# A change to a kernel

A Trainium2 kernel in raw Bass. Each change is traced through the code before it is run; then its result is given, and at the end why.

## The inputs

From the reference program:

~~~python
D_MODEL = 2048
BATCH = 1
SEQ = 256
DEPTH = 4
N_MIXERS = 4
N_SSD = (DEPTH + 3) // 4
N_FOX = (DEPTH + 2) // 4
N_MLA = (DEPTH + 1) // 4
N_S5 = DEPTH // 4
ALPHA = (2.0 * DEPTH) ** 0.25
BETA = (8.0 * DEPTH) ** -0.25
LN_EPS = 1e-5
RMS_EPS = 1e-6
Q_BLOCK = 128
SSD_EXPAND = 2
SSD_D_INNER = SSD_EXPAND * D_MODEL
SSD_HEADDIM = 64
SSD_HEADS = SSD_D_INNER // SSD_HEADDIM
SSD_GROUPS = 8
SSD_STATE = 128
SSD_CONV = 4
SSD_CHUNK = 128
SSD_CONV_DIM = SSD_D_INNER + 2 * SSD_GROUPS * SSD_STATE
SSD_IN_DIM = SSD_D_INNER + SSD_CONV_DIM + SSD_HEADS
DT_PROJ_SCALE = 0.1
FOX_HEADS = 16
FOX_HEAD_DIM = D_MODEL // FOX_HEADS
FOX_WIDTH = FOX_HEADS * FOX_HEAD_DIM
FOX_IN_DIM = 4 * FOX_WIDTH + FOX_HEADS
FGATE_PROJ_SCALE = 0.1
MLA_HEADS = 16
MLA_Q_RANK = 512
MLA_KV_RANK = 512
MLA_NOPE = 128
MLA_ROPE = 64
MLA_V = 128
MLA_WIDTH = MLA_HEADS * MLA_V
MLA_IN_DIM = MLA_Q_RANK + MLA_KV_RANK + MLA_ROPE + MLA_WIDTH
ROPE_BASE = 10000.0
S5_WIDTH = D_MODEL
S5_GROUP = 16
def setup_inputs(seed=0):
    out = dict(first_inputs(seed))
    for name, value in second_inputs(seed + 1).items():
        if name != "x":
            out[name + "_2"] = value
    return out
def setup_inputs(seed=0):
    import zlib
    import numpy as np
    out = dict(_drawn_inputs(seed))
    spreads = {}
    factors = {'ssd_conv_b': 5.59,
     'ssd_norm_w': 8.0,
     'mla_q_norm': 8.0,
     'mla_kv_norm': 8.0,
     's5_lambda_re': 64.0,
     's5_lambda_im': 64.0,
     's5_log_step': 64.0,
     's5_b_re': 64.0,
     's5_b_im': 64.0,
     's5_c_re': 64.0,
     's5_c_im': 64.0,
     's5_d': 6.666,
     's5_w_glu': 2.892,
     's5_b_glu': 8.0,
     'g_mix_2': 3.149,
     'diff_lambda_2': 4.531,
     'diff_subln_2': 5.566,
     'g_cross_2': 8.0,
     'g_mem_2': 8.0,
     'g_ffn_2': 4.094,
     'conv_b_2': 28.654,
     'g_final_2': 7.703}
    for name, (base, spread) in spreads.items():
        noise = np.random.default_rng([zlib.crc32(name.encode()), seed]).standard_normal(out[name].shape)
        drawn = base * np.exp(spread * noise) if base else spread * noise
        out[name] = jnp.asarray(drawn.astype(out[name].dtype))
    for name, factor in factors.items():
        out[name] = (out[name] * factor).astype(out[name].dtype)
    return out
~~~

## The kernel

This version passes the check below. Parts that the changes do not touch are left out, as marked.

~~~python
from contextlib import ExitStack
import numpy as np
import concourse.bass as bass
from concourse import mybir
F32 = mybir.dt.float32
F32R = mybir.dt.float32r
I32 = mybir.dt.int32
ACT = mybir.ActivationFunctionType
ALU = mybir.AluOpType
AX = mybir.AxisListType
P = 128
T = 256
TT = T // P
D = 2048
KC = D // P
N = 512
# ... lines 17 to 21 left out
LN_EPS, RMS_EPS = 1e-5, 1e-6
# ... lines 23 to 32 left out
CKV_SLOT = S5_SLOT + 64
# ... lines 34 to 37 left out
def weight_stream(w):
# ... lines 39 to 50 left out
    def columns(m, *ranges, rows=D):
        for r in range(0, rows, 4 * P):
            put(*[(m, r, 4, c, n) for c, n in ranges])
    def rows(m, r, k):
        for c in range(0, D, N):
# ... lines 56 to 73 left out
    for b in range(5):
        for h in range(4 * b, min(4 * b + 4, FOX_HEADS)):
            columns(w["fox_w_in"], *[(i * D + h * P, P) for i in range(4)])
            if h == 0:
                narrow(w["fox_w_in"][:, 4 * D:])
# ... lines 79 to 119 left out
    for r in range(0, D, 4 * P):
# ... lines 121 to 181 left out
    add = np.zeros((16, 512), np.float32)
# ... lines 183 to 186 left out
def arrays(w):
    w = {k: np.asarray(v) for k, v in w.items()}
    one = {k: v[0] if v.ndim > 1 and v.shape[0] == 1 else v for k, v in w.items()}
    def cols(m):
        return np.ascontiguousarray(m.reshape(-1, P).T)
    con, hot, add = shape_constants()
    taps = np.concatenate([one["ssd_conv_w"], one["ssd_conv_b"][None]]).reshape(5, 48, P).transpose(2, 0, 1)
    ff = np.concatenate([one["conv_w_2"], one["conv_b_2"][None]]).reshape(4, 44, P).transpose(2, 0, 1)
    return {
# ... lines 196 to 211 left out
        "s5_b": np.stack([one[k].reshape(64, P, 16).transpose(1, 0, 2).reshape(P, 1024)
                          for k in ("s5_b_re", "s5_b_im")], 1).reshape(P, D),
        "s5_c": np.stack([one[k].transpose(0, 2, 1).reshape(64, P, 16).transpose(1, 0, 2).reshape(P, 1024)
                          for k in ("s5_c_re", "s5_c_im")], 1).reshape(P, D),
# ... lines 216 to 236 left out
def wait(engine, sem, at, k=0):
# ... lines 238 to 261 left out
def program(nc, a, keep):
    def sb(name, shape, dt=F32, within=keep):
        return within.enter_context(nc.sbuf_tensor(name, shape, dt))
    def sem(name):
        return keep.enter_context(nc.semaphore(name))
    acc = sb("acc", [P, TT, D])
# ... lines 268 to 272 left out
    gain = sb("gain", [P, D])
    offs = sb("offs", [P, D])
# ... lines 275 to 284 left out
    mstats = sb("mstats", [P, TT, 4, 6])
    mv = sb("mv", [P, TT, 2])
    powin = sb("powin", [P, 4])
# ... lines 288 to 296 left out
    with ExitStack() as s:
        src = sb("src", [P, TT, D], within=s)
# ... lines 299 to 326 left out
    with ExitStack() as s:
        nat = sb("nat", [P, 2, TT, N], within=s)
# ... lines 329 to 333 left out
        probT = sb("probT", [P, 512], within=s)
# ... lines 335 to 367 left out
        with ExitStack() as s2:
            toep = sb("toep", [P, 16, 384], within=s2)
            with ExitStack() as s3:
                rows2 = sb("rows2", [P, D], within=s3)
                rhot = sb("rhot", [48, N], within=s3)
                rvec = sb("rvec", [MIX_HEADS, N], within=s3)
                rtab = sb("rtab", [48, 16], within=s3)
            memk = sb("memk", [P, MEM_HEADS, T], within=s2)
            memv = small[:, :, :].rearrange("p (t c) n -> p t (c n)", t=TT)
            toep_row = toep[:, :, :].rearrange("p h t -> p (h t)")
            cprob = toep_row[:, 0:D].rearrange("p (h q k) -> p h q k", h=MEM_HEADS, q=TT)
            cprobT = toep_row[:, D:2 * D].rearrange("p (h n) -> p h n", h=MEM_HEADS)
            cmax = sb("cmax", [P, MEM_HEADS, TT], within=s2)
            csum = sb("csum", [P, MEM_HEADS, TT], within=s2)
            lrow = sb("lrow", [P, 4, 64], within=s2)
            lprod = sb("lprod", [P, 2, 64], within=s2)
            lam = sb("lam", [P, 4], within=s2)
            subg = sb("subg", [P, 1], within=s2)
            knat = sb("knat", [P, TT, N], within=s2)
    memory = (offs, rows2)
    with ExitStack() as s:
        uy5 = sb("uy5", [P, KC + 1, T], within=s)
        z5 = sb("z5", [P, KC, T], within=s)
        bs5 = sb("bs5", [P, 2, 4, 4, 32], within=s)
        cs5 = sb("cs5", [P, 2, 4, 5, 32], within=s)
        wb5 = sb("wb5", [P, 2, 4, P], within=s)
        bg5 = sb("bg5", [P, KC], within=s)
        halfpi = sb("halfpi", [P, 16], within=s)
        pows5 = sb("pows5", [P, 2, 5, 2, 64], within=s)
        w5 = sb("w5", [P, 4, T], within=s)
        trig5 = sb("trig5", [P, 2, T], within=s)
        co5 = sb("co5", [P, 2, 64], within=s)
        d5 = sb("d5", [P, 64], within=s)
        spare = small[:, :, :].rearrange("p c n -> p (c n)")
        par5 = spare[:, 0:192].rearrange("p (a t) -> p a t", a=3)
        tmp5 = spare[:, 192:704].rearrange("p (a t) -> p a t", a=8)
        q5 = bs5[:, :, :, :, :].rearrange("p x j s i -> p (x j) (s i)").rearrange("p (k b) t -> p k (b t)", b=2)
        tz5 = cs5[:, :, :, :, :].rearrange("p x j n i -> p (x j n i)")[:, 0:4 * T].rearrange("p (k t) -> p k t", k=4)
        b5 = gain[:, :].rearrange("p (c t i) -> p c t i", c=2, i=16)
        c5 = offs[:, :].rearrange("p (c t i) -> p c t i", c=2, i=16)
        q4 = small[:, :, :].rearrange("p c n -> p (c n)").rearrange("p (a t) -> p a t", a=4)
    with ExitStack() as s:
        natg = sb("natg", [P, TT, N], within=s)
        natu = sb("natu", [P, TT, N], within=s)
        gc = sb("gc", [P, 4, T], within=s)
        tg = sb("tg", [P, 4, T], within=s)
        hh = sb("hh", [P, 4, T], within=s)
        fw = sb("fw", [P, 4, 44], within=s)
        fwg = sb("fwg", [P, 4, 4], within=s)
    banks = keep.enter_context(nc.psum_tensor("banks", [P, 8, N], F32))
    bank = [banks[:, i, :] for i in range(8)]
    pairs = [(bank[0], bank[1]), (bank[2], bank[3])]
    COPIES = 32
    acs_dram = nc.dram_tensor("acs_scratch", [SSD_HEADS, T], F32, kind="Internal").ap()
    cum_dram = nc.dram_tensor("cum_scratch", [FOX_HEADS, T], F32, kind="Internal").ap()
    turns_dram = nc.dram_tensor("turns_scratch", [16, P, T], F32, kind="Internal").ap()
    rvec_dram = nc.dram_tensor("rvec_scratch", [COPIES, MIX_HEADS, N], F32, kind="Internal").ap()
    raw_loaded = [sem(f"raw_loaded{i}") for i in range(RAWS)]
    hi_ready = sem("hi_ready")
    lo_ready = sem("lo_ready")
    slots_used = sem("slots_used")
    free = [sem("pair0_free"), sem("pair1_free")]
    params_loaded = sem("params_loaded")
    ident_loaded = sem("ident_loaded")
    x_loaded = [sem(f"x_loaded{tt}") for tt in range(TT)]
    norm_loaded = sem("norm_loaded")
    src_ready = sem("src_ready")
    xt_done = sem("xt_done")
# ... lines 436 to 441 stand in the diff
    act_done = sem("act_done")
    pe_asked = sem("pe_asked")
    kpeT_done = sem("kpeT_done")
    nat_ready = sem("nat_ready")
    head_nat = sem("head_nat")
    lat_done = sem("lat_done")
    lath_ready = sem("lath_ready")
    latl_ready = sem("latl_ready")
    dt_asked = sem("dt_asked")
    dt_exp = sem("dt_exp")
    dt_rows = sem("dt_rows")
    dt_turned = sem("dt_turned")
    dt_ready = sem("dt_ready")
    gate_rows = sem("gate_rows")
    cum_done = sem("cum_done")
    cum_stored = sem("cum_stored")
    cumk_loaded = sem("cumk_loaded")
    kpe_rows = sem("kpe_rows")
    kpe_turned = sem("kpe_turned")
    out_stored = sem("out_stored")
    turned = sem("turned")
    conv_ready = sem("conv_ready")
    tanh_ready = sem("tanh_ready")
    x_silu = sem("x_silu")
    back_done = sem("back_done")
    bnat_ready = sem("bnat_ready")
    xdt_ready = sem("xdt_ready")
    cb_done = sem("cb_done")
    cb_ready = sem("cb_ready")
    acs_stored = sem("acs_stored")
    arow_loaded = sem("arow_loaded")
    seg_ready = sem("seg_ready")
    decay_ready = sem("decay_ready")
    m_ready = sem("m_ready")
    ydiag_done = sem("ydiag_done")
    y_read = sem("y_read")
    state_done = sem("state_done")
    state_ready = sem("state_ready")
    yoff_done = sem("yoff_done")
    gated = sem("gated")
    squared = sem("squared")
    normed = sem("normed")
    yt_done = sem("yt_done")
    yh_ready = sem("yh_ready")
    yl_ready = sem("yl_ready")
    qkT_done = sem("qkT_done")
    qkT_ready = sem("qkT_ready")
    scores_done = sem("scores_done")
    logits_ready = sem("logits_ready")
    probs_ready = sem("probs_ready")
    mixed_ready = sem("mixed_ready")
    probT_done = sem("probT_done")
    probT_ready = sem("probT_ready")
    pv_done = sem("pv_done")
    head_ready = sem("head_ready")
    headT_done = sem("headT_done")
    headh_ready = sem("headh_ready")
    headl_ready = sem("headl_ready")
    rope_ready = sem("rope_ready")
    rvec_ready = sem("rvec_ready")
    rvec_stored = sem("rvec_stored")
    toep_loaded = sem("toep_loaded")
    par_loaded = sem("par_loaded")
    step_ready = sem("step_ready")
    theta_ready = sem("theta_ready")
    sines_ready = sem("sines_ready")
    norm5_ready = sem("norm5_ready")
    s5_loaded = sem("s5_loaded")
# ... lines 510 to 589 left out
    def first_lows(pool, slot, r):
        pool.wait_ge(src_ready, 4 * (r - 1) + 2)
        for n in range(slot, slot + (1 if slot == S5_SLOT else 2)):
# ... lines 593 to 607 left out
        wl = WL[:, place, 0:chunks * width].rearrange("p (k n) -> p k n", k=chunks)
        lo, hi = cols or (0, width)
        for k in only or range(chunks):
            for tt in tts:
                out = pairs[pair][tt][:, lo:hi]
                at = slice(tt * P, tt * P + P)
                start, stop = first and k == 0, last and k == chunks - 1
                nc.tensor.matmul(out, xh[:, k0 + k, at], wh[:, k, lo:hi], start=start, stop=False)
                nc.tensor.matmul(out, xh[:, k0 + k, at], wl[:, k, lo:hi], start=False, stop=False)
                ins = nc.tensor.matmul(out, xl[:, k0 + k, at], wh[:, k, lo:hi], start=False, stop=stop)
        if done:
            ins.then_inc(slots_used, 1)
    def products_across(pe, n, pair, s, ks=range(4)):
        wait(pe, lo_ready, n, 1)
        place = n.first % PARTS
        wh = WH[:, place, :].rearrange("p (k n) -> p k n", k=4)
        wl = WL[:, place, :].rearrange("p (k n) -> p k n", k=4)
        for k in ks:
            for c in range(4):
                out = banks[:, 2 * pair + c // 2, (c % 2) * T:(c % 2) * T + T]
                at = slice(c * P, c * P + P)
                start, stop = s == 0 and k == 0 and c % 2 == 0, s == 3 and k == 3 and c % 2 == 1
                nc.tensor.matmul(out, wh[:, k, at], XH[:, 4 * s + k, :], start=start, stop=False)
                nc.tensor.matmul(out, wl[:, k, at], XH[:, 4 * s + k, :], start=False, stop=False)
                ins = nc.tensor.matmul(out, wh[:, k, at], XL[:, 4 * s + k, :], start=False, stop=stop)
        if ks[-1] == 3:
            ins.then_inc(slots_used, 1)
    def out_products_of(pe, claims, n, c, pair, chunks=4, first=0):
        wait(pe, free[pair], claims.claim(pair))
        products(pe, n.plus(c), chunks, N, pair, True, True, YH, YL, k0=first)
    def begin_half(pe, claims, slot, chunks, begun, c, upto):
        if begun[c] == 0 and c % 2 == 0:
            wait(pe, free[c // 2], claims.claim(c // 2))
        half_products(pe, At(slot + c), chunks, bank[c][:, :], 0, range(begun[c], upto))
        begun[c] = upto
    def last_products(pe, claims, slot, i, source, chunks=4, begun=(0, 0, 0, 0)):
        for tt in range(TT):
            for c in range(4):
                if c % 2 == 0 and (tt or not begun[c]):
                    wait(pe, free[c // 2], claims.claim(c // 2))
                rest = range(0 if tt else begun[c], chunks)
                half_products(pe, At(slot + c), chunks, bank[c][:, :], tt, rest).then_inc(slots_used if tt else half_done, 1)
                if tt == 1 and c == 2 and i is not None:
                    turn_groups(pe, i, source, 0, 2)
        if i is not None:
            turn_groups(pe, i, source, 2, 4)
    def half_products(pe, n, chunks, out, tt, ks):
        wait(pe, lo_ready, n, 1)
        place = n.first % PARTS
        wh = WH[:, place, 0:chunks * N].rearrange("p (k n) -> p k n", k=chunks)
        wl = WL[:, place, 0:chunks * N].rearrange("p (k n) -> p k n", k=chunks)
        at = slice(tt * P, tt * P + P)
        for k in ks:
            nc.tensor.matmul(out, YH[:, k, at], wh[:, k, :], start=k == 0, stop=False)
            nc.tensor.matmul(out, YH[:, k, at], wl[:, k, :], start=False, stop=False)
            ins = nc.tensor.matmul(out, YL[:, k, at], wh[:, k, :], start=False, stop=k == chunks - 1)
        return ins
    def first_products(pe, claims, n, width, pair, i, source):
        wait(pe, free[pair], claims.claim(pair))
        for s in range(2):
            pe.wait_ge(xl_ready, 8 * i + s + 1)
            products(pe, n.plus(s), 4, width, pair, s == 0, False, k0=4 * s, tts=(0,), done=False)
        turn_groups(pe, i, source, 4, 6)
        for s in range(2):
            pe.wait_ge(xl_ready, 8 * i + 4 + s + 1)
            products(pe, n.plus(s), 4, width, pair, s == 0, False, k0=4 * s, tts=(1,))
            turn_groups(pe, i, source, 6 + s, 7 + s)
        pe.wait_ge(xl_ready, 8 * i + 7)
# ... lines 676 to 682 stand in the diff
        else:
            dve.wait_ge(slots_used, slot + c + 1)
        at = acc[:, tt, c * N:c * N + N]
# ... lines 686 to 693 stand in the diff
        for tt in range(TT):
            at = acc[:, tt, c * N:c * N + N]
            ins = nc.vector.tensor_tensor(at, at, pairs[pair][tt][:, :], ALU.add)
        ins.then_inc(free[pair], 1)
    def evacuate(act, dst, pair, n, width=N):
        wait(act, slots_used, n, 1)
        for tt in range(TT):
            ins = nc.scalar.activation(dst[:, tt, 0:width], pairs[pair][tt][:, 0:width], ACT.Copy)
        ins.then_inc(free[pair], 1)
    asked = {"act": 0, "pe": 0, "pow": 0}
    served_pe, served_act, served_pool = [0], [0], [0]
    def ask(kind):
        asked[kind] += 1
        return asked[kind]
    def narrow_products(pe, n, out):
        wait(pe, lo_ready, n, 1)
        place = n.first % PARTS
        wh = WH[:, place, :].rearrange("p (k n) -> p k n", k=KC)
        wl = WL[:, place, :].rearrange("p (k n) -> p k n", k=KC)
        for k in range(KC):
            nc.tensor.matmul(out, wh[:, k, :], XH[:, k, :], start=k == 0, stop=False)
            nc.tensor.matmul(out, wl[:, k, :], XH[:, k, :], start=False, stop=False)
            ins = nc.tensor.matmul(out, wh[:, k, :], XL[:, k, :], start=False, stop=k == KC - 1)
        ins.then_inc(slots_used, 1)
    def turn_groups(pe, i, source, lo, hi):
        for q in range(lo, hi):
            tt, c = q // 4, 4 * (q % 4)
            if i == 0:
                pe.wait_ge(x_loaded[tt], 16)
                pe.wait_ge(ident_loaded, 16)
            else:
                pe.wait_ge(src_ready, 4 * turn_after[i] + 2 * tt + c // 8 + 1)
            wait(pe, xl_ready, 8 * i + q - 3)
            for k in range(4):
                ins = nc.tensor.transpose(bank[4 + q % 4][:, k * P:k * P + P],
                                          rows_of(source, tt, slice((c + k) * P, (c + k + 1) * P)), ident)
            ins.then_inc(xt_done, 1)
    def turn_high(act, i, lo=0, hi=8):
        for q in range(lo, hi):
            tt, c = q // 4, 4 * (q % 4)
            if i == 5:
                act.wait_ge(slots_used, CKV_SLOT + 2 * (q % 4) + 2)
            act.wait_ge(xt_done, 8 * i + q + 1)
            nc.scalar.activation(XH[:, c:c + 4, tt * P:tt * P + P],
                                 bank[4 + q % 4][:, :].rearrange("p (k t) -> p k t", k=4), ACT.Copy).then_inc(xh_ready, 1)
    def turn_low(dve, i, lo=0, hi=8):
        for q in range(lo, hi):
            tt, c = q // 4, 4 * (q % 4)
            dve.wait_ge(xh_ready, 8 * i + q + 1)
            at = (slice(None), slice(c, c + 4), slice(tt * P, tt * P + P))
            nc.vector.tensor_tensor(XL[at], bank[4 + q % 4][:, :].rearrange("p (k t) -> p k t", k=4),
                                    XH[at].bitcast(F32), ALU.subtract).then_inc(xl_ready, 1)
    def scale_residual(dve):
        for tt in range(TT):
            nc.vector.tensor_scalar(acc[:, tt, :], acc[:, tt, :], ALPHA, None, ALU.mult)
        dve.drain()
    turn_after = {0: 0, 1: 0, 2: 1, 3: 2, 4: 3, 5: 5, 6: 6, 7: 7}
    HALVES = [(tt, slice(h * D // 2, (h + 1) * D // 2)) for tt in range(TT) for h in range(2)]
    def statistics(dve, source, c):
# ... lines 753 to 769 stand in the diff
            dve.wait_ge(lo_ready, slot + 3 + LEAD)
            split_low(dve, At(slot + 3 + LEAD))
# ... lines 772 to 783 stand in the diff
        split_high(act, At(slot + 3 + LEAD))
        if i is not None:
            turn_high(act, i, 4, 6)
            split_high(act, At(slot + 4 + LEAD), True)
            turn_high(act, i, 6, 8)
    def aggregate(dve, tt, of=stats):
        dve.drain()
        nc.vector.bn_aggr(mv[:, tt, :], of[:, tt, :, :].rearrange("p c s -> p (c s)"))
        dve.drain()
    def layer_norm(r):
        def norm(dve, tt):
            aggregate(dve, tt)
            nc.vector.tensor_scalar(powin[:, tt:tt + 1], mv[:, tt, 1:2], LN_EPS, None, ALU.add).then_inc(pow_asked, 1)
            dve.wait_ge(norm_loaded, norm_count[r])
            halves = [at for t, at in HALVES if t == tt]
            for at in halves:
                nc.vector.scalar_tensor_tensor(acc[:, tt, at], acc[:, tt, at], mv[:, tt, 0:1], gain[:, at],
                                               ALU.subtract, ALU.mult)
            dve.drain()
            dve.wait_ge(pow_done, ask("pow"))
            for at in halves:
                nc.vector.scalar_tensor_tensor(acc[:, tt, at], acc[:, tt, at], powout[:, tt:tt + 1], offs[:, at],
                                               ALU.mult, ALU.add).then_inc(src_ready, 1)
        return norm
    def rows_of(x, tt, at):
# ... lines 809 to 820 stand in the diff
                if t == tt:
                    nc.vector.scalar_tensor_tensor(rows_of(target, tt, at), rows_of(source, tt, at), powout[:, one],
                                                   gain[:, at], ALU.mult, ALU.mult).then_inc(src_ready, 1)
        return norm
    def power(pool, count, lo=0, hi=TT):
        wait(pool, pow_asked, count)
        nc.gpsimd.tensor_tensor(powout[:, lo:hi], powin[:, lo:hi], con[:, C_NHALF:C_NHALF + hi - lo],
                                ALU.pow).then_inc(pow_done, 1)
    def norm_powers(pool, slot=None, r=None):
        for tt in range(TT):
            served_pool[0] += 1
            power(pool, served_pool[0], tt, tt + 1)
            if tt == 0 and slot is not None:
                first_lows(pool, slot, r)
    LAYER_NORMS = (1, 2, 3, 5)
    norm_count = {}
    loads = 0
    for r in range(1, 10):
        loads += 32 if r in LAYER_NORMS else 16
        norm_count[r] = loads
    def load_norm(pool, r):
        if r > 1:
            pool.wait_ge(src_ready, 4 * (r - 1))
        pool.dma_start(gain[:, :], a["gains"][r - 1, :].partition_broadcast(P)).then_inc(norm_loaded, 16)
        if r in LAYER_NORMS:
            pool.dma_start(offs[:, :], a["ln_b"][LAYER_NORMS.index(r), :].partition_broadcast(P)).then_inc(norm_loaded, 16)
    def ssd_tensor(pe, claims):
        def turn_rows():
            pe.wait_ge(dt_rows, 1)
            for i, rows in enumerate((dtT, acsT, eaT)):
                for c in range(TT):
                    at = (i * TT + c) * 64
                    ins = nc.tensor.transpose(bank[6][:, at:at + 64], rows[:, c * P:c * P + P], ident[0:64, 0:64])
            ins.then_inc(dt_turned, 1)
        def turn_out(g):
            wait(pe, normed, g, 1)
            for k in range(4):
                for tt in range(TT):
                    ins = nc.tensor.transpose(bank[6 + k // 2][:, (k % 2) * T + tt * P:(k % 2) * T + tt * P + P],
                                              yn[:, tt, k * P:k * P + P], ident)
            ins.then_inc(yt_done, 1)
        def diagonal(g, c):
            wait(pe, m_ready, g.times(4), 2 * c + 2)
            wait(pe, xdt_ready, g, 1)
            if c == 1:
                wait(pe, state_ready, g, 1)
            for e in range(E8):
                ins = nc.tensor.matmul(bank[4 + c][:, e * 64:e * 64 + 64], em[:, c, e, :],
                                       xdt[:, c, e * 64:e * 64 + 64], start=True, stop=True)
            ins.then_inc(ydiag_done, 1)
        def group(g, n, first, last):
            if not first:
                turn_out(g.plus(-1))
            wait(pe, free[1], claims.claim(1))
            for s in range(4):
                products(pe, n.plus(s), 4, N, 1, s == 0, s == 3, k0=4 * s)
            if first:
                turn_rows()
            wait(pe, free[0], claims.claim(0))
            products(pe, n.plus(4), 4, N, 0, True, False)
            wait(pe, nat_ready, g.times(2), 1)
            wait(pe, y_read, g.times(3))
            if first:
                pe.wait_ge(dt_ready, 1)
            else:
                wait(pe, yl_ready, g)
            for k in range(6):
                for tt in range(TT):
                    source = natx[:, tt, k * P:k * P + P] if k < 4 else natbc[:, tt, (k - 4) * P:(k - 3) * P]
# ... lines 890 to 925 left out
        first_products(pe, claims, At(0), 256, 0, 0, acc)
# ... lines 927 to 935 left out
        last_products(pe, claims, FOX_SLOT - 4, 1, acc)
    def ssd_scalar(act):
# ... lines 938 to 957 left out
        def group(g, n, first, last):
# ... lines 959 to 996 left out
            for tt in range(TT):
                ins = nc.scalar.activation(tz[:, tt, :], yn[:, tt, :], ACT.Square, accum_out=ss[:, tt:tt + 1])
# ... lines 999 to 1016 left out
        last_splits(act, FOX_SLOT - 4, 1)
# ... lines 1018 to 1021 left out
    def ssd_vector(dve):
# ... lines 1023 to 1086 left out
        def group(g, n, first, last):
# ... lines 1088 to 1185 left out
            nc.vector.tensor_scalar(powin[:, 0:TT], ss[:, :], 1.0 / (4 * N), RMS_EPS, ALU.mult,
                                    ALU.add).then_inc(pow_asked, 1)
# ... lines 1188 to 1203 left out
        last_out(dve, FOX_SLOT - 4, 1, layer_norm(1))
# ... lines 1205 to 1223 left out
    MLA_HEAD, MIX_HEAD, CROSS_HEAD = 16, 32, 48
# ... lines 1225 to 1231 left out
    def turn_qk(pe, m, p, kind):
# ... lines 1233 to 1237 left out
        for j, at in enumerate((0, K_AT[kind])):
            for tt in range(TT):
                ins = nc.tensor.transpose(bank[4][:, j * T + tt * P:j * T + tt * P + P],
                                          nat[:, p, tt, at:at + P], ident)
# ... lines 1242 to 1268 left out
    def values(pe, m, p, kind):
        wait(pe, probT_ready, m, 1)
        wait(pe, headl_ready, m)
        v = [nat[:, p, tt, V_AT[kind]:V_AT[kind] + P] for tt in range(TT)]
        nc.tensor.matmul(bank[7][:, 0:P], probT[:, 0:P], v[0], start=True, stop=True)
        nc.tensor.matmul(bank[7][:, P:T], probT[:, P:2 * P], v[0], start=True, stop=False)
        nc.tensor.matmul(bank[7][:, P:T], probT[:, 2 * P:3 * P], v[1], start=False, stop=True).then_inc(pv_done, 1)
    def turn_head(pe, m):
        wait(pe, head_ready, m, 1)
        for tt in range(TT):
            ins = nc.tensor.transpose(bank[7][:, T + tt * P:T + tt * P + P], yh[:, tt, :], ident)
        ins.then_inc(headT_done, 1)
    def head_to_sbuf(act, m, p, pair, n, kind):
        wait(act, slots_used, n, 1)
        wait(act, head_ready, m, -1)
        for tt in range(TT):
            ins = nc.scalar.activation(nat[:, p, tt, 0:WIDTH[kind]], pairs[pair][tt][:, 0:WIDTH[kind]], ACT.Copy)
        ins.then_inc(free[pair], 1)
        act.drain()
        if kind == "fox":
            nc.scalar.activation(tzh[:, p, :, :], nat[:, p, :, 384:512], ACT.Tanh, scale=0.5).then_inc(head_nat, 1)
        else:
            act.drain().then_inc(head_nat, 1)
    def exponentials(act, m, kind):
        wait(act, logits_ready, m, 1)
        wait(act, probT_done, m)
        for c in range(2 if kind == "diff" else 1):
            for q, lo, keys in ((0, 0, P), (1, P, T)):
                nc.scalar.activation((prob, prob2)[c][:, lo:lo + keys], (logit, logit2)[c][:, lo:lo + keys], ACT.Exp,
                                     bias=nmax[:, c, q:q + 1], accum_out=psum_[:, c, q:q + 1])
# ... lines 1299 to 1310 left out
    def logits(dve, m, kind):
# ... lines 1312 to 1333 left out
        for c in range(2 if kind == "diff" else 1):
            for q, lo, keys in ((0, 0, P), (1, P, T)):
                ins = nc.vector.tensor_reduce(nmax[:, c, q:q + 1], (logit, logit2)[c][:, lo:lo + keys], axis=AX.X,
# ... lines 1337 to 1351 left out
    def probs_to_sbuf(dve, m, kind):
# ... lines 1353 to 1357 left out
        nc.vector.tensor_copy(probT[:, 0:384], bank[6][:, 0:384]).then_inc(probT_ready, 1)
    def head_output(dve, m, p, kind, place):
        if kind == "fox":
            nc.vector.scalar_tensor_tensor(zz[:, :, :], tzh[:, p, :, :], 1.0, nat[:, p, :, 384:512], ALU.add, ALU.mult)
# ... lines 1362 to 1364 left out
        for tt in range(TT):
# ... lines 1366 to 1379 left out
        nc.vector.tensor_reduce(ay[:, :], zz[:, :, :], axis=AX.X, op=ALU.add)
        dve.drain()
        nc.vector.tensor_scalar(powin[:, 0:TT], ay[:, :], 1.0 / P, RMS_EPS, ALU.mult, ALU.add).then_inc(pow_asked, 1)
        wait(dve, pow_done, m, 1 - MIX_HEAD + POWERS_BEFORE_MIX)
        for tt in range(TT):
# ... lines 1385 to 1391 left out
    def fox_tensor(pe, claims):
        def turn_gates():
            pe.wait_ge(gate_rows, 1)
            for tt in range(TT):
                nc.tensor.transpose(bank[7][:, T + tt * 16:T + tt * 16 + 16], cumT[:, tt * P:tt * P + P],
                                    ident[0:16, 0:16])
            for h in range(2):
                ins = nc.tensor.matmul(bank[6][:, h * T:h * T + T], ident[0:16, h:h + 1].to_broadcast([16, P]), cumT[:, :],
                                       start=True, stop=True)
            ins.then_inc(cum_done, 1)
        def body(m, n, first):
            o = 0
            for h in range(4):
                pair, p = h % 2, h % 2
                before, two = not (first and h == 0), not (first and h < 2)
                if first and h == 0:
                    first_products(pe, claims, n, N, pair, 1, acc)
                else:
                    wait(pe, free[pair], claims.claim(pair))
                for s in range(4):
                    if not (first and h == 0):
                        products(pe, n.plus(4 * h + s + o), 4, N, pair, s == 0, s == 3, k0=4 * s)
                    if s == 0 and two:
                        turn_head(pe, m.plus(h - 2))
                    if s == 0 and before:
                        turn_qk(pe, m.plus(h - 1), 1 - p, "fox")
                    if s == 1 and before:
                        scores(pe, m.plus(h - 1), "fox")
                    if s == 2 and before:
                        turn_probs(pe, m.plus(h - 1), "fox")
                    if s == 3 and before:
                        values(pe, m.plus(h - 1), 1 - p, "fox")
                    if s == 0 and first and h == 1:
                        turn_gates()
                if h == 0 and first:
                    narrow_products(pe, n.plus(4), bank[7][:, 0:T])
                    o = 1
                if h == 1 and not first:
                    o = 4
                    wait(pe, headl_ready, m)
                    for c in range(4):
                        out_products_of(pe, claims, n.plus(8), c, c % 2)
        body(At(0), At(FOX_SLOT), True)
        with pe.Fori(1, 4) as it:
            claims.loop(it, (4, 4))
            body(At(0, 4, it), At(FOX_SLOT - 3, 20, it), False)
            claims.end(3)
        last_heads_tensor(pe, claims, FOX_HEADS - 1, "fox", MLA_SLOT - 4, 2, acc)
    def last_heads_tensor(pe, claims, m, kind, slot, i, source, chunks=4, begun=None):
        begun = begun or [0, 0, 0, 0]
        def begin(c, upto):
            begin_half(pe, claims, slot, chunks, begun, c, upto)
        turn_head(pe, At(m - 1))
        turn_qk(pe, At(m), m % 2, kind)
        if chunks == 4:
            pe.wait_ge(headl_ready, m - 1)
            begin(0, 2)
        scores(pe, At(m), kind)
        pe.wait_ge(headl_ready, m)
        begin(0, chunks - 1)
        begin(1, chunks - 1)
        turn_probs(pe, At(m), kind)
        begin(2, chunks - 1)
        values(pe, At(m), m % 2, kind)
        begin(3, chunks - 1)
        turn_head(pe, At(m))
        pe.wait_ge(headl_ready, m + 1)
        last_products(pe, claims, slot, i, source, chunks, begun)
    def last_heads_scalar(act, m, kind, slot, i, places=4):
        place = m % places
        head_high(act, At(m - 1), (m - 1) % places, kind)
# ... lines 1463 to 1469 stand in the diff
        head_low(dve, At(m - 1), (m - 1) % places, kind)
        if kind == "flat":
            split_low(dve, At(slot + LEAD - 1))
        logits(dve, At(m), kind)
        split_low(dve, At(slot + LEAD))
# ... lines 1475 to 1481 stand in the diff
            act.wait_ge(act_asked, served_act[0])
            nc.scalar.activation(f2[:, :], f2[:, :], ACT.Exp, scale=-1.0)
            act.drain()
            nc.scalar.activation(f3[:, :], f2[:, :], ACT.Ln, bias=1.0).then_inc(act_done, 1)
        def body(m, n, first):
            o = 0
            for h in range(4):
                p = h % 2
                before, two = not (first and h == 0), not (first and h < 2)
                for s in range(4):
                    split_high(act, n.plus(4 * h + s + o + LEAD))
                    if s == 0 and two:
                        head_high(act, m.plus(h - 2), (h - 2) % 4, "fox")
                    if s == 1 and before:
                        exponentials(act, m.plus(h - 1), "fox")
                head_to_sbuf(act, m.plus(h), p, p, n.plus(4 * h + 3 + o), "fox")
                if h == 0 and first:
                    split_high(act, n.plus(4 + LEAD))
                    forget_gates()
                    o = 1
                if h == 1 and not first:
                    o = 4
                    for c in range(4):
                        split_high(act, n.plus(8 + c + LEAD))
        body(At(0), At(FOX_SLOT), True)
        with act.Fori(1, 4) as it:
            body(At(0, 4, it), At(FOX_SLOT - 3, 20, it), False)
        last_heads_scalar(act, FOX_HEADS - 1, "fox", MLA_SLOT - 4, 2)
    def fox_vector(dve):
        def forget_gates(n):
            dve.wait_ge(params_loaded, 16 * 6)
            wait(dve, slots_used, n, 1)
            nc.vector.tensor_scalar(f1[:, :], bank[7][0:16, 0:T], fcol[:, 0:1], None, ALU.add)
            dve.drain()
            nc.vector.scalar_tensor_tensor(f2[:, :], f1[:, :], -1.0, f1[:, :], ALU.mult, ALU.max).then_inc(act_asked, 1)
            dve.wait_ge(act_done, ask("act"))
            nc.vector.tensor_scalar(lf[:, :], f2[:, :], 1.0, None, ALU.add)
            dve.drain()
            nc.vector.reciprocal(cumT[:, :], lf[:, :])
            nc.vector.scalar_tensor_tensor(lf[:, :], lf[:, :], -1.0, f2[:, :], ALU.add, ALU.subtract)
            dve.drain()
            nc.vector.tensor_tensor(lf[:, :], lf[:, :], cumT[:, :], ALU.mult)
            dve.drain()
            nc.vector.tensor_tensor(f3[:, :], f3[:, :], lf[:, :], ALU.subtract)
            dve.drain()
            nc.vector.scalar_tensor_tensor(lf[:, :], f1[:, :], 0.0, f3[:, :], ALU.min, ALU.subtract)
            dve.drain()
            for c in range(TT):
                if c:
                    dve.drain()
                nc.vector.tensor_tensor_scan(cumT[:, c * P:c * P + P], ones[0:16, :], lf[:, c * P:c * P + P],
                                             cumT[:, P - 1:P] if c else 0.0, ALU.mult, ALU.add)
            dve.drain().then_inc(gate_rows, 1)
        def gate_columns():
            dve.wait_ge(cum_done, 1)
            nc.vector.tensor_copy(cumq[:, :, :].rearrange("p t h -> p (t h)"), bank[7][:, T:T + 32])
            nc.vector.tensor_copy(cumk[:, 0:2, :].rearrange("p h t -> p (h t)"), bank[6][:, :])
            dve.drain()
        def body(m, n, first):
            o = 0
            for h in range(4):
                p = h % 2
                before, two = not (first and h == 0), not (first and h < 2)
                for s in range(4):
                    split_low(dve, n.plus(4 * h + s + o + LEAD))
                    if s == 0 and two:
                        head_low(dve, m.plus(h - 2), (h - 2) % 4, "fox")
                    if s == 0 and before:
# ... lines 1550 to 1576 left out
    def mla_tensor(pe, claims):
        first_products(pe, claims, At(MLA_SLOT), N, 0, 2, acc)
# ... lines 1579 to 1586 left out
        for tt in range(TT):
# ... lines 1588 to 1601 left out
        for tt in range(TT):
# ... lines 1603 to 1675 left out
        m, begun = At(MIX_HEAD - 2), [0, 0, 0, 0]
# ... lines 1677 to 1679 left out
        begin_half(pe, claims, S5_SLOT - 4, 4, begun, 0, 1)
        begin_half(pe, claims, S5_SLOT - 4, 4, begun, 1, 1)
        turn_probs(pe, m, "mla")
        begin_half(pe, claims, S5_SLOT - 4, 4, begun, 2, 1)
        values(pe, m, 0, "mla")
        last_heads_tensor(pe, claims, MIX_HEAD - 1, "mla", S5_SLOT - 4, 3, acc, 4, begun)
    def mla_scalar(act):
# ... lines 1687 to 1698 left out
        for j in range(2):
            for tt in range(TT):
                nc.scalar.activation(probT[:, :], lat[:, j, tt, :], ACT.Square, accum_out=psum_[:, j, tt:tt + 1])
# ... lines 1702 to 1777 left out
    def mla_vector(dve):
# ... lines 1779 to 1783 left out
        for tt in range(TT):
# ... lines 1785 to 1810 left out
        nc.vector.tensor_scalar(powin[:, :], psum_[:, :, :].rearrange("p j t -> p (j t)"), 1.0 / N, RMS_EPS, ALU.mult,
                                ALU.add).then_inc(pow_asked, 1)
# ... lines 1813 to 1831 left out
        def turn_queries(m, p):
            wait(dve, head_nat, m, 1)
            wait(dve, qkT_done, m)
            rotate(nat[:, p, :, :], 128, qpe).then_inc(rope_ready, 1)
# ... lines 1836 to 1929 left out
    def s5_tensor(pe, claims):
# ... lines 1931 to 1976 left out
        turn_groups(pe, 3, acc, 4, 6)
        for i in range(4):
            pe.wait_ge(xl_ready, 28 + i + 1)
            across(i)
            if i < 2:
                turn_groups(pe, 3, acc, 6 + i, 7 + i)
# ... lines 1983 to 2164 left out
    def s5_vector(dve):
# ... lines 2166 to 2282 left out
        def add_outs(j, i, swap=0):
            for c in range(4):
                split_to(i + c + LEAD)
                add_out(dve, At(n + i), c, (c + swap) % 2)
                if j < 2:
                    nc.vector.bn_stats(mstats[:, j, c, :], memory[j][:, c * N:c * N + N])
# ... lines 2289 to 2298 left out
        memory_norm(dve, 0, mstats)
# ... lines 2300 to 2305 left out
        memory_norm(dve, 1, mstats)
# ... lines 2307 to 2310 left out
        slot = CKV_SLOT - 4
        for c in range(4):
# ... lines 2313 to 2315 left out
            add_out(dve, At(slot), c, c % 2)
            statistics(dve, acc, c)
# ... lines 2318 to 2442 left out
    def memory_vector(dve):
        residual, mixed = layer_norm(5), rms_norm(6, acc, src)
# ... lines 2445 to 2451 left out
        nc.vector.tensor_reduce(lam[:, 2:4], lprod[:, :, :], axis=AX.X, op=ALU.add).then_inc(act_asked, 1)
        residual(dve, 1)
        split_low(dve, At(CKV_SLOT + 2 + LEAD))
        for tt in range(TT):
            split_low(dve, At(CKV_SLOT + 3 + 2 * tt + LEAD))
            for c in range(4):
                nc.vector.bn_stats(stats[:, tt, c, :], acc[:, tt, c * N:c * N + N])
# ... lines 2459 to 2466 left out
        for tt in range(TT):
# ... lines 2468 to 2569 left out
    def mix_vector(dve):
# ... lines 2571 to 2603 left out
        last_heads_vector(dve, CROSS_HEAD - 1, "flat", CROSS_SLOT - 4, 6, rms_norm(7, acc, src), 2)
# ... lines 2605 to 2610 left out
    def cross_tensor(pe, claims):
# ... lines 2612 to 2614 left out
        for h in HEADS:
            for tt in range(TT):
                ins = nc.tensor.transpose(bank[4 + h // 2][:, (h % 2) * T + tt * P:(h % 2) * T + tt * P + P],
                                          nat[:, 0, tt, h * P:h * P + P], ident)
        ins.then_inc(cqT_done, 1)
        qT = nat[:, 1, :, :].rearrange("p t (h n) -> p (t h) n", n=T)
# ... lines 2621 to 2643 left out
        for h in HEADS:
            for tt in range(TT):
                ins = nc.tensor.transpose(bank[4 + h // 2][:, (h % 2) * T + tt * P:(h % 2) * T + tt * P + P],
                                          nat[:, 0, tt, h * P:h * P + P], ident)
# ... lines 2648 to 2650 left out
    def cross_scalar(act):
        for s in range(4):
            split_high(act, At(CROSS_SLOT + s + LEAD))
        evacuate(act, nat[:, 0, :, :], 0, At(CROSS_SLOT + 3))
        act.drain().then_inc(cq_nat, 1)
        for h in HEADS:
            act.wait_ge(cmax_ready, h + 1)
            for tt in range(TT):
                ins = nc.scalar.activation(cprob[:, h, tt, :], bank[CROSS_BANKS[h]][:, tt * T:tt * T + T], ACT.Exp,
                                           scale=SCALE["flat"], bias=cmax[:, h, tt:tt + 1],
                                           accum_out=csum[:, h, tt:tt + 1])
# ... lines 2662 to 2666 left out
        last_splits(act, CROSS_SLOT + 4, 7)
    def cross_vector(dve):
# ... lines 2669 to 2671 left out
        qT = nat[:, 1, :, :].rearrange("p t (h n) -> p (t h n)", n=T)
# ... lines 2673 to 2675 left out
        for h in HEADS:
            dve.wait_ge(cs_done, h + 1)
            nc.vector.tensor_reduce(cmax[:, h, :], bank[CROSS_BANKS[h]][:, :].rearrange("p (t k) -> p t k", t=TT),
                                    axis=AX.X, op=ALU.max, negate=True)
# ... lines 2680 to 2687 left out
        for tt in range(TT):
            ins = nc.vector.tensor_tensor(nat[:, 0, tt, :].rearrange("p (h n) -> p h n", n=P),
# ... lines 2690 to 2698 left out
        last_out(dve, CROSS_SLOT + 4, 7, rms_norm(8, acc, src))
# ... lines 2700 to 2745 left out
    def ffn_scalar(act):
# ... lines 2747 to 2773 left out
        last_splits(act, SLOTS - 4, None)
    def ffn_vector(dve):
# ... lines 2776 to 2829 left out
        last_out(dve, SLOTS - 4, None, rms_norm(9, acc, src))
    block = keep.enter_context(nc.Block())
    @block.sync
    def _(sp):
        def load_x(tt):
            sp.dma_start(acc[:, tt, :], a["x"][tt * P:tt * P + P, :]).then_inc(x_loaded[tt], 16)
# ... lines 2836 to 2850 left out
        for tt in range(TT):
# ... lines 2852 to 2945 left out
    def _(pe):
        claims = Claims()
        turn_groups(pe, 0, acc, 0, 4)
# ... lines 2949 to 2956 left out
def kernel(**inputs):
# ... lines 2958 to 2964 left out
    a["y"] = nc.dram_tensor("out_y", (T, D), F32, kind="ExternalOutput").ap()
    build(nc, a)
    result = run_bass_kernel_spmd(nc, [ins], core_ids=[0])
    return result.results[0]["out_y"].reshape(1, T, D)
~~~

## The check

Each version is built for the chip and then run in the instruction-level simulator with its race detector on. The run must end, and the outputs must be finite and agree with the reference within bounds. A version can fail by a data race, a semaphore race, a deadlock, NaN or inf, wrong values, a read of memory that it has not written, or a refusal by the build. The simulator fills memory that was never written with NaN and refuses most reads of bytes that still belong to an earlier tile.

## Change 1, to the kernel above

~~~diff
--- before.py
+++ after.py
@@ -436,6 +436,8 @@
     xh_ready = sem("xh_ready")
     xl_ready = sem("xl_ready")
     half_done = sem("half_done")
+    half_added = sem("half_added")
+    squares_done = sem("squares_done")
     pow_asked = sem("pow_asked")
     pow_done = sem("pow_done")
     act_asked = sem("act_asked")
@@ -676,7 +678,7 @@
         products(pe, n.plus(2), 4, width, pair, False, False, k0=8)
         pe.wait_ge(xl_ready, 8 * i + 8)
         products(pe, n.plus(3), 4, width, pair, False, True, k0=12)
-    def add_half(dve, slot, tt, c):
+    def add_half(dve, slot, tt, c, squares=False):
         if tt == 0:
             half_count[0] += 1
             dve.wait_ge(half_done, half_count[0])
@@ -686,8 +688,18 @@
         ins = nc.vector.tensor_tensor(at, at, bank[c][:, :], ALU.add)
         if c % 2:
             ins.then_inc(free[c // 2], 1)
+        if squares:
+            dve.drain().then_inc(half_added, 1)
+            return
         dve.drain()
         nc.vector.bn_stats(stats[:, tt, c, :], at)
+    def square_half_of(act, tt, c):
+        act.wait_ge(half_added, 4 * tt + c + 1)
+        if c:
+            act.drain()
+        nc.scalar.activation(probT[:, :], acc[:, tt, c * N:c * N + N], ACT.Square, accum_out=mstats[:, tt, c, 0:1])
+        if c == 3:
+            act.drain().then_inc(squares_done, 1)
     half_count = [0]
     def add_out(dve, n, c, pair):
         wait(dve, slots_used, n, c + 1)
@@ -753,17 +765,17 @@
         dve.drain()
         for tt in range(TT):
             nc.vector.bn_stats(stats[:, tt, c, :], source[:, tt, c * N:c * N + N])
-    def last_out(dve, slot, i, norm, begun=False):
+    def last_out(dve, slot, i, norm, begun=False, squares=False):
         if not begun:
             split_low(dve, At(slot + LEAD))
         for c in range(4):
-            add_half(dve, slot, 0, c)
+            add_half(dve, slot, 0, c, squares)
         norm(dve, 0)
         for c in range(3):
-            add_half(dve, slot, 1, c)
+            add_half(dve, slot, 1, c, squares)
         if i is not None:
             turn_low(dve, i, 0, 2)
-        add_half(dve, slot, 1, 3)
+        add_half(dve, slot, 1, 3, squares)
         norm(dve, 1)
         if i is not None:
             turn_low(dve, i, 2, 6)
@@ -772,12 +784,21 @@
             turn_low(dve, i, 6, 7)
             split_low(dve, At(slot + 4 + LEAD), True)
             turn_low(dve, i, 7, 8)
-    def last_splits(act, slot, i, begun=False):
+    def last_splits(act, slot, i, begun=False, squares=False):
         if not begun:
             split_high(act, At(slot + LEAD))
+        if squares:
+            for c in range(4):
+                square_half_of(act, 0, c)
         split_high(act, At(slot + 1 + LEAD))
+        if squares:
+            for c in range(2):
+                square_half_of(act, 1, c)
         if i is not None:
             turn_high(act, i, 0, 2)
+        if squares:
+            for c in range(2, 4):
+                square_half_of(act, 1, c)
         split_high(act, At(slot + 2 + LEAD))
         if i is not None:
             turn_high(act, i, 2, 4)
@@ -809,12 +830,18 @@
         return x[tt][:, at] if isinstance(x, tuple) else x[:, tt, at]
     def rms_norm(r, source, target):
         def norm(dve, tt, of=stats):
-            aggregate(dve, tt, of)
             one = slice(tt, tt + 1)
-            nc.vector.tensor_tensor(powin[:, one], mv[:, tt, 0:1], mv[:, tt, 0:1], ALU.mult)
-            dve.drain()
-            nc.vector.scalar_tensor_tensor(powin[:, one], powin[:, one], RMS_EPS, mv[:, tt, 1:2], ALU.add,
-                                           ALU.add).then_inc(pow_asked, 1)
+            if r == 7:
+                dve.wait_ge(squares_done, tt + 1)
+                nc.vector.tensor_reduce(powin[:, one], mstats[:, tt, :, 0], axis=AX.X, op=ALU.add)
+                dve.drain()
+                nc.vector.tensor_scalar(powin[:, one], powin[:, one], 1.0 / D, RMS_EPS, ALU.mult, ALU.add).then_inc(pow_asked, 1)
+            else:
+                aggregate(dve, tt, of)
+                nc.vector.tensor_tensor(powin[:, one], mv[:, tt, 0:1], mv[:, tt, 0:1], ALU.mult)
+                dve.drain()
+                nc.vector.scalar_tensor_tensor(powin[:, one], powin[:, one], RMS_EPS, mv[:, tt, 1:2], ALU.add,
+                                               ALU.add).then_inc(pow_asked, 1)
             dve.wait_ge(norm_loaded, norm_count[r])
             dve.wait_ge(pow_done, ask("pow"))
             for t, at in HALVES:
@@ -1463,7 +1490,7 @@
         split_high(act, At(slot + LEAD))
         exponentials(act, At(m), kind)
         head_high(act, At(m), place, kind)
-        last_splits(act, slot, i, True)
+        last_splits(act, slot, i, True, squares=i == 6)
     def last_heads_vector(dve, m, kind, slot, i, norm, places=4):
         place = m % places
         qk_to_sbuf(dve, At(m), kind)
@@ -1475,7 +1502,7 @@
         probs_to_sbuf(dve, At(m), kind)
         head_output(dve, At(m), m % 2, kind, place)
         head_low(dve, At(m), place, kind)
-        last_out(dve, slot, i, norm, True)
+        last_out(dve, slot, i, norm, True, squares=i == 6)
     def fox_scalar(act):
         def forget_gates():
             served_act[0] += 1
~~~

### Trace

1. Hunks in order.
 - Two semaphores, `half_added` and `squares_done`.
 - `add_half` gains `squares`: the drain carries `half_added` and `bn_stats` is skipped.
 - New `square_half_of` on ScalarE reads acc[:, tt, c*512:+512] and writes probT [P,512] and mstats[:, tt, c, 0:1].
 - `last_out` passes the flag on.
 - `last_splits` places the squares: four for tt 0 before `split_high(slot+1+LEAD)`, two for tt 1 after it, and two after `turn_high(i,0,2)`.
 - `rms_norm` for r == 7 waits `squares_done`, reduces mstats and writes powin.
 - `last_heads_scalar` and `last_heads_vector` set `squares=i == 6`.

2. Do both sides enable it exactly once, together? The vector side is `last_heads_vector(dve, CROSS_HEAD - 1, "flat", CROSS_SLOT - 4, 6, rms_norm(7, acc, src), 2)`: i is 6 and r is 7. Fox passes i = 2 and MLA passes slot `S5_SLOT - 4` with i = 3. Cross calls `last_out` directly with 7 and r = 8, without the flag. The ScalarE call for the mix heads is left out. Its i must be 6 for its turn_high counts to meet the vector side's turn_low counts, so the two agree. The call comes once, outside any loop in the printed lines, so absolute wait values from zero are usable.

3. Semaphore values. VectorE increments half_added once per half: 1..4 for tt 0 and 5..8 for tt 1. ScalarE waits 4*tt+c+1: 1,2,3,4 and then 5,6,7,8. squares_done goes to 1 after (0,3) and to 2 after (1,3), and the norms wait 1 and 2. Each has a single incrementing engine and only rises, so no other increment can meet a wait.

4. Deadlock, first half? VectorE adds c = 0..3 on half_done and then sits in norm(0) on squares_done >= 1. ScalarE comes from head_high into last_splits with begun True, so it goes straight to four squares needing half_added 1..4. PE's tt 0 products need slots up to slot+3. The old code already ran these four adds before any later VectorE split, so those parts do not depend on the moved `split_high(slot+1+LEAD)`. ScalarE finishes c = 3, drains and increments, and norm(0) goes on. The pool's `power` for tt 0 comes before `first_lows`, which waits src_ready and is therefore behind norm(0). It needs the later high splits only afterwards.

5. Second half. ScalarE does split_high(slot+1+LEAD). Its place may need slots_used from PE's tt 1 products. PE's c = 0 needs free[0], given by add_half(0,1), and c = 2 needs free[1], given by add_half(0,3). Both are already issued. VectorE adds (1,0), (1,1), (1,2), giving half_added 5, 6, 7, then turn_low(0,2) waits for xh_ready. ScalarE squares (1,0) and (1,1) on 5 and 6, then turn_high(0,2) waits xt_done from PE's `turn_groups(pe, i, source, 0, 2)`. That sits after tt 1, c = 2, and waits src_ready from norm(0), already met. turn_low(0,2) ends and add_half(1,3) makes 8. ScalarE squares (1,2) and (1,3), squares_done becomes 2 and norm(1) proceeds. If (1,3) had stood before turn_high(0,2) there would be a cycle; it stands after. No cycle is visible.

6. Is the acc half complete when ScalarE reads it? `dve.drain().then_inc(half_added, 1)` follows the add; the Trainium skill's PSUM page says an increment on a drain waits for the engine to be idle. VectorE's next writes go to other halves. After the norms VectorE only reads acc until a later phase, and both tiles' squares are behind squares_done by then.

7. `free[c // 2]` is still on the add itself. ScalarE reads acc and not PSUM, so no bank conflict arises.

8. Who else holds probT? PE reads it in `values` for the last head. PE's turn_head(m) comes after that, and head_output and head_high for m depend on those results before the first half_added. VectorE's `tensor_copy(probT...)` is also earlier and drained. In cross, cprobT is a view of toep rather than probT. The readers are finished before the first square.

9. Overlay question: src lives in one ExitStack and nat and probT in a later one, so the phases share bytes, and rms_norm(7) writes src. Could tt 1's squares into probT destroy src[0] while PE transposes it? src is 2*2048*4 = 16384 bytes, and tile 0 is its first 8192. nat is the first tensor of its stack, 2*2*512*4 = 8192 bytes, and probT comes after it. With both stacks opening at the same base, probT starts at 8192 or beyond and can touch at most src[1]. src[1] is written in norm(1) behind `dve.wait_ge(squares_done, tt + 1)` = 2, after every probT write. The allocations between are left out, but they only push probT further.

10. ScalarE against itself: consecutive squares both write probT. `if c: act.drain()` separates c = 1, 2, 3; for (1,0) the drain at (0,3) serves. (0,0) follows head_high, which has no printed probT write. Good on each trip.

11. mstats is allocated in `keep` and not overlaid. Its earlier users are VectorE's bn_stats and memory_norm in the S5 phase, long before half_added 1. The reduce reads mstats[:, tt, :, 0], shape [P,4] with step 6. All four columns are written by accum_out and covered by the drain before squares_done. No unwritten column is read; columns 1..5 are ignored.

12. powin: VectorE reduces to [P,1], drains, then scales in place and increments pow_asked. The pool's earlier read of powin was finished, since head_output waited pow_done. The request count is still one per tile. Dropping `aggregate` removes its leading drain, but add_half's drain already covers acc before the norm reads it.

13. Values: before, mean² + eps + var; now sum(x²)/2048 + 1e-6. These are the same quantity in fp32. Square with accum_out has the form already used for ss, and Square is a cheap function found in the sets. Operands are SBUF fp32 with 512 elements in and out. No SBUF growth.

14. Weighing: no fault was found. The riskiest access is ScalarE's scratch write to probT, in a stack that shares bytes with src; nat's 8192 bytes in front keep it off src[0], and should it reach src[1], `dve.wait_ge(squares_done, tt + 1)` before norm(1) orders it. The remaining doubt rests on left-out allocations and the hidden scalar call. The forecast is that this version passes.

Verdict before the run: it passes the check (chance of passing: 88 in 100).

### Result

The version passed the check. It also gave the right result on a Trainium2 chip.

## Why change 1 passed

A near version failed with a data race:

~~~text
RaceCondition: Single-core race (core 0)
WRITE(nat) without proper synchronization with prior op READ(src) which is PE instruction #13624, but this WRITE is only synchronized with PE instructions through #13593.
Prior Instruction I-16747 :  PE Matmult wait:S[xl_ready]>=48 out=[dt.float32@banks_set+3584:[[4096, 128], [1, 128]]] in=[dt.float32@con_set:[[1252, 128], [1, 128]], dt.float32@src_set+1536:[[4096, 128], [1, 128]]] start_tensor_calc=True stop_tensor_calc=True is_transpose=True tile_size=(128, 128) tile_position=(0, 0) 
[cut]
~~~

From that version to this one:

~~~diff
--- before.py
+++ after.py
@@ -698,5 +698,5 @@
         if c:
             act.drain()
-        nc.scalar.activation(nat[:, 1, tt, :], acc[:, tt, c * N:c * N + N], ACT.Square, accum_out=mstats[:, tt, c, 0:1])
+        nc.scalar.activation(probT[:, :], acc[:, tt, c * N:c * N + N], ACT.Square, accum_out=mstats[:, tt, c, 0:1])
         if c == 3:
             act.drain().then_inc(squares_done, 1)
~~~

The easiest break is the place where ScalarE dumps its squares. In this version the dump goes to probT. nat takes 2*2*512*4 = 8192 bytes per partition and probT is allocated after it. The near version's message reports a write to nat racing a read of `src_set+1536`, so the two tensors overlap. If they share a base, probT starts beyond src[0] and could reach at most src[1], which `norm(dve, 1)` writes after `dve.wait_ge(squares_done, tt + 1)` has seen 2.

The near version wrote `nat[:, 1, tt, :]`. For tt = 1 that is elements 1024 + 512 = 1536 to 2047, the same as src[0] columns 1536 to 2047. PE's transpose group q = 3 of i = 6 reads them; its wait 8*6 + 3 - 3 = 48 is the `xl_ready` value in the message. Those src[0] rows are written by norm(0), before ScalarE's tt 1 squares. Two of the tt 1 squares stand before ScalarE's `turn_high(act, i, 0, 2)` and two after it, and that call waits only for the first two groups, so nothing holds any of these writes behind group 3. The message names the pair; that it was a tt 1 square is likely, from the offset.

The deciding rule comes from the code and the message: scratch shared with src must avoid src[0] from norm(0)'s write until PE's transposes have read it.

The trace in hindsight. The forecast was right. Step 9 decided it: it asked whether the tt 1 squares could destroy src[0] while PE transposes it, and used nat's 8192 bytes to put probT beyond that tile. Step 9 assumed that both stacks open at one base; the near message's nat against src pair, at offset 1536, supports that. Step 2 inferred the hidden scalar call's i = 6, and steps 8 and 10 rested on head_output and head_high lines that are left out. The pass settles these doubts for the simulator, and the chip run gave the right result. The deadlock walk in steps 4 and 5 agrees with the run having ended.

To carry over. When a change moves work to another engine and gives it a throwaway output in an overlaid buffer, compute its byte range against each tensor of the other overlay and name the wait that orders it with every reader and every writer of the same bytes there.
